# A change to a kernel

A Trainium2 kernel in raw Bass. Each change is traced through the code before it is run; then its result is given, and at the end why.

## The inputs

From the reference program:

~~~python
D_MODEL = 1024
BATCH = 1
SEQ = 256
DEPTH = 2
GRID_W = 64
CTX_LEN = 256
Q_BLOCK = 128
ROPE_BASE = 10000.0
EPS = 1e-6
MLA_HEADS = 8
MLA_NOPE = 64
MLA_ROPE = 32
MLA_QK = MLA_NOPE + MLA_ROPE
MLA_V = 64
MLA_Q_RANK = 384
MLA_KV_RANK = 256
GQA_HEADS = 8
GQA_KV_HEADS = 2
GQA_GROUP = GQA_HEADS // GQA_KV_HEADS
GQA_DIM = 64
FOUR_GROUPS = 4
FOUR_GROUP_DIM = 128
FOUR_WIDTH = FOUR_GROUPS * FOUR_GROUP_DIM
D_FF = 2816
CONV_W = 3
N_BRANCH = 3
KV_COLS = MLA_KV_RANK + MLA_ROPE + 2 * GQA_KV_HEADS * GQA_DIM
Q_COLS = MLA_Q_RANK + GQA_HEADS * GQA_DIM
FOUR_START = KV_COLS + Q_COLS
GATE_START = FOUR_START + FOUR_WIDTH
IN_COLS = GATE_START + N_BRANCH * D_MODEL
A_HEADS = 8
A_HEAD_DIM = 64
A_WIDTH = A_HEADS * A_HEAD_DIM
DILATED_PATTERNS = ((128, 1), (512, 4), (2048, 16))
A_HALF_STEPS = 64
A_BLOCK = 64
REL_BUCKETS = 32
REL_MAX_DISTANCE = 1024
B_HEADS = 4
B_KEY_DIM = 128
B_VAL_DIM = 256
B_K_WIDTH = B_HEADS * B_KEY_DIM
B_V_WIDTH = B_HEADS * B_VAL_DIM
CHUNK = 32
def setup_inputs(seed=0):
    out = dict(first_inputs(seed))
    for name, value in second_inputs(seed + 1).items():
        if name != "x":
            out[name + "_2"] = value
    return out
def setup_inputs(seed=0):
    import zlib
    import numpy as np
    out = dict(_drawn_inputs(seed))
    spreads = {}
    factors = {'ctx': 2.968,
     'b_mod': 3.808,
     'g_norm1': 8.0,
     'g_norm2': 6.056,
     'g_cq': 8.0,
     'g_ckv': 8.0,
     'g_qn_mla': 8.0,
     'g_kn_mla': 8.0,
     'g_qn_gqa': 8.0,
     'g_kn_gqa': 8.0,
     'conv_b': 8.0,
     'gla_gate_up_2': 2.674,
     'gla_gate_bias_2': 7.741,
     'gla_norm_2': 28.764,
     'hgrn_lower_bounds_2': 8.0,
     'hgrn_norm_2': 25.542,
     'rel_bias_2': 8.0}
    for name, (base, spread) in spreads.items():
        noise = np.random.default_rng([zlib.crc32(name.encode()), seed]).standard_normal(out[name].shape)
        drawn = base * np.exp(spread * noise) if base else spread * noise
        out[name] = __import__('jax').numpy.asarray(drawn.astype(out[name].dtype))
    for name, factor in factors.items():
        out[name] = (out[name] * factor).astype(out[name].dtype)
    return out
~~~

## The kernel

This version passes the check below. Parts that the changes do not touch are left out, as marked.

~~~python
from contextlib import ExitStack
import concourse.bass as bass
import numpy as np
from concourse import mybir
F32 = mybir.dt.float32
F32R = mybir.dt.float32r
U32 = mybir.dt.uint32
ALU = mybir.AluOpType
ACT = mybir.ActivationFunctionType
AX = mybir.AxisListType
P = 128
D = 1024
KD = D // P
SEQ = 256
DEPTH = 2
# ... lines 16 to 28 left out
MOD_TILES = MOD // P
# ... lines 30 to 53 left out
COLS = 256
CHUNK8 = KD * COLS
DOWN_ROWS = (6, 6, 5, 5)
AFTER_DOWN = tuple(COLS * k for k in DOWN_ROWS[1:] + (KD,))
OUT_ROWS = 6
GEMM_BANKS = 4
SHEET_ROWS = [109, 88, 109, 88, 52, DEPTH * MOD_TILES, 2 * KD]
T_TAP0, T_TAP1, T_G1, T_G2, T_CKV, T_CQ = 0, 44, 88, 96, 104, 106
T_TAP2, T_CONVB = 0, 44
T_GATE_BIAS, T_GLA, T_HGRN, T_LB = 0, 8, 16, 28
# ... lines 64 to 69 stand in the diff
class Units:
    def __init__(self):
        self.turn, self.made, self.reads = 0, 0, [0] * GEMM_BANKS
        self.loop = None
    def bank(self):
        b = self.turn % GEMM_BANKS
# ... lines 76 to 78 left out
    def event(self):
        self.made += 1
        return self.made_now()
    def made_now(self):
        return self.made if self.loop is None else self.loop[0] * self.loop[1] + self.made
    def reads_now(self, b, back=0):
        n = self.reads[b] - back
        return n if self.loop is None or not self.loop[2][b] else self.loop[0] * self.loop[2][b] + n
    def enter(self, i, banks, events):
        per = [0] * GEMM_BANKS
        for j in range(banks):
            per[(self.turn + j) % GEMM_BANKS] += 1
# ... lines 91 to 97 left out
class Tally:
    def __init__(self, sem):
        self.sem, self.n, self.loop = sem, 0, None
# ... lines 101 to 136 left out
def two_block_kernel(nc, a, out):
    ctx = ExitStack()
    with ctx:
        def sb(name, shape, dt=F32):
            return ctx.enter_context(nc.sbuf_tensor(name, shape, dt))
        def sem(name):
            return ctx.enter_context(nc.semaphore(name))
        pb = [ctx.enter_context(nc.psum_tensor(f"bank{i}", [P, 512], F32)) for i in range(8)]
# ... lines 145 to 151 left out
        sil_c = sb("sil_c", [P, KD, 2])
        mod_t = sb("mod_t", [P, DEPTH, MOD_TILES, 2])
# ... lines 154 to 158 left out
        RAW, SPLIT, ACTS, X = (sum(SIZES[:i]) for i in range(4))
# ... lines 160 to 168 left out
        def rows(n, at, words):
            start, region = [r for r in regions if r[0] <= at][-1]
            return region[0:n, at - start:at - start + words]
        def view(at, *shape):
            return shaped(rows(P, at, int(np.prod(shape))), shape)
# ... lines 174 to 178 left out
            return (rounded(name + "_coarse", at, *shape), rounded(name + "_fine", at + int(np.prod(shape)), *shape))
        raw_w = view(RAW, RING, SLOT)
        w_co, w_fi = parts("weights", SPLIT, PAIRS, SLOT)
        hT = parts("normed", ACTS, KD, 512)
        squares = view(X, 4 * D)
# ... lines 184 to 191 stand in the diff
        diff_sb = rows(HEADS, X + 21136, DIFFS)
        kT = view(SPLIT, 10, 512)
        latq = view(SPLIT + 5120, 3, 512)
        w_uq_sb = view(SPLIT + 6656, 3, 768)
        o_both = rounded("branch_out", X, 4, 2, KD * P).rearrange("p t s (k n) -> p t s k n", k=KD)
# ... lines 197 to 209 left out
        gate_rows = rows(2 * KD, X + 17024, 512)
# ... lines 211 to 238 left out
        lrT = rows(2 * GATE_RANK, X + 24064, SEQ)
        up_sb = shaped(rows(2 * GATE_RANK, X + 16384, 2 * 512), (2, 512))
# ... lines 241 to 250 left out
        gate_dram = nc.dram_tensor("gate_rows", [2 * DEPTH, 2 * KD, P], F32, kind="Internal").ap()
        diff_dram = nc.dram_tensor("bias_by_distance", [HEADS, DIFFS], F32, kind="Internal").ap()
        first_loaded = sem("first_loaded")
        x_loaded, loaded = sem("x_loaded"), sem("loaded")
        landed = [sem(f"weights_landed{i}") for i in range(RING)]
        coarse_ready, fine_ready = sem("coarse_ready"), sem("fine_ready")
# ... lines 257 to 262 stand in the diff
        x_done = sem("x_done")
        roots_ready, xn_ready = sem("roots_ready"), sem("xn_ready")
        h_coarse, h_ready, act_coarse = sem("h_coarse"), sem("h_ready"), sem("act_coarse")
        ukv_loaded, uq_loaded, dft_loaded = sem("ukv_loaded"), sem("uq_loaded"), sem("dft_loaded")
        raw_ready, sq_ready, ssh_ready = sem("raw_ready"), sem("sq_ready"), sem("ssh_ready")
        rsh_ready, nrm_ready = sem("rsh_ready"), sem("nrm_ready")
        scores_done, max_done, exp_done = sem("scores_done"), sem("max_done"), sem("exp_done")
        pT_done, pT_copied, biased = sem("pT_done"), sem("pT_copied"), sem("biased")
        conv_mid, silu_done, m_done = sem("conv_mid"), sem("silu_done"), sem("m_done")
        bias_loaded, up_cleared, up_loaded = sem("bias_loaded"), sem("up_cleared"), sem("up_loaded")
        tri_loaded, ln_loaded, ln_root = sem("tri_loaded"), sem("ln_loaded"), sem("ln_root")
        abs_ready, lng_ready, gate_ready = sem("abs_ready"), sem("lng_ready"), sem("gate_ready")
        d_ready, exps_ready = sem("d_ready"), sem("exps_ready")
        qe_ready, kd_ready, qd_ready = sem("qe_ready"), sem("kd_ready"), sem("qd_ready")
        scan_read, o_sq, y_ready = sem("scan_read"), sem("o_sq"), sem("y_ready")
        f_ready, lb_ready, lb_diff = sem("f_ready"), sem("lb_ready"), sem("lb_diff")
        out_saved = sem("out_saved")
# ... lines 280 to 287 left out
        def _(pe):
# ... lines 289 to 306 left out
            def begin():
                b = u.bank()
                if u.loop is not None or u.reads[b] > 1:
                    pe.wait_ge(bank_read[b], u.reads_now(b, 1))
                return pb[b]
            def end(mm):
                mm.then_inc(gemm_done, 1)
                u.event()
            def evacuated(reads=None):
                for b in range(GEMM_BANKS):
                    if u.reads[b]:
                        pe.wait_ge(bank_read[b], u.reads_now(b) if reads is None else reads[b])
# ... lines 319 to 332 left out
            def transposes(ins, parts_in=P, width=P):
                ps = begin()
                for j, blk in enumerate(ins):
                    w = blk.shape[1]
                    mm = nc.tensor.transpose(ps[0:w, j * width:j * width + parts_in], blk, ident[0:parts_in, 0:parts_in])
                end(mm)
# ... lines 339 to 358 left out
                ps = begin()
                for k in range(k_rows):
                    mm = nc.tensor.matmul(ps[:, 0:n], acts[:, k, t * P:(t + 1) * P], w[:, k, c0:c0 + n],
                                          start=(k == 0), stop=(k == k_rows - 1))
                end(mm)
            def mod_product():
# ... lines 365 to 378 stand in the diff
                    mod_copied.append((b, u.reads[b]))
            def norm(nt, project=False):
                for t in range(nt):
                    seen_next(xn_ready)
                    for half in range(2):
# ... lines 384 to 458 left out
            def heads_loop(heads, score, value, p_sb, pT_sb, keys_of, scores_read, fill, fills, after):
                base = seen[scores_read].n
                seen[scores_read].next(heads)
                for i in range(heads + 3):
                    if i < heads:
# ... lines 464 to 467 left out
                        nc.tensor.matmul(pb[4 + J % 2][:, 0:keys_of(i)[1] * P], q, k, start=True, stop=True).then_inc(scores_done, 1)
                    if 2 <= i < heads + 2:
# ... lines 470 to 473 left out
                        for kt in range(keys_of(i - 2)[1]):
                            mm = nc.tensor.transpose(pb[6 + J % 2][:, kt * P:(kt + 1) * P],
# ... lines 476 to 489 left out
            def gate_transposes():
                evacuated()
                ps = begin()
                for l in range(DEPTH):
                    for use, sec in enumerate((2, 5)):
                        blk = mod_t[:, l, sec * KD:(sec + 1) * KD, :].rearrange("p k s -> p (k s)")
# ... lines 496 to 498 left out
            def fourier(l):
# ... lines 500 to 502 left out
                for j in range(times + 1):
                    if j < times:
                        s, g = divmod(j, FOUR_GROUPS)
                        ps = begin()
                        b = (u.turn - 1) % GEMM_BANKS
# ... lines 508 to 512 left out
                    if j >= 1:
                        b, n = copied[j - 1]
                        pe.wait_ge(bank_read[b], n)
# ... lines 516 to 574 left out
            def ffn_down(l):
                nt = items_of(l)
                made = seen[m_done].n
                with pe.Fori(0, D // COLS) as i:
                    enter_loop(i, nt, 3 + nt, [1] * 4, True)
                    k0, accs = 0, []
                    for part, rows in enumerate(DOWN_ROWS):
                        w = split_weights(rows, COLS)
                        pe.wait_ge(m_done, made + k0 + rows)
                        for t in range(nt):
                            if part == 0:
                                accs.append(begin())
                            mm = token_rows(accs[t][:, 0:COLS], mT_parts, k0, t, w, rows, COLS, part == 0, part == 3)
                            if part == 3:
                                end(mm)
                        if part < 3:
                            end(mm)
                        k0 += rows
# ... lines 593 to 598 stand in the diff
                mod_product()
            pe.wait_ge(loaded, 16 * OTHER_LOADS)
# ... lines 601 to 607 stand in the diff
                norm(4, project=True)
                project(l)
                latents(l)
                heads_prep(l)
                attend(l)
                if l == 0:
# ... lines 614 to 727 left out
            for grp in range(2):
                v = vb[:, :, grp * 512:(grp + 1) * 512]
                for d in range(2):
# ... lines 731 to 734 left out
                    scan_out(d, B_VAL, v, pb[6:8], chained)
# ... lines 736 to 758 left out
        def _(act):
# ... lines 760 to 771 left out
            def take():
                b = u.bank()
                act.wait_ge(gemm_done, u.event())
                return b, pb[b]
            def skip(n=1):
                for _ in range(n):
                    u.bank()
                    u.event()
            def read(ins, b):
                ins.then_inc(bank_read[b], 1)
# ... lines 782 to 786 left out
            def evacuated():
                for b in range(GEMM_BANKS):
                    if u.reads[b]:
                        act.wait_ge(bank_read[b], u.reads_now(b))
            def seen_next(s, by=1):
                act.wait_ge(s, seen[s].next(by))
            def copy_out(dst, m=P, n=512):
                b, ps = take()
                read(nc.scalar.copy(dst, ps[0:m, 0:n]), b)
# ... lines 796 to 821 left out
            def norm(l, second, nt, updates):
# ... lines 823 to 826 left out
                nc.scalar.activation(small[:, 4:4 + nt], small[:, 0:nt], ACT.Sqrt, scale=1.0 / D,
                                     bias=eps[:, 0:1]).then_inc(roots_ready, 1)
# ... lines 829 to 832 left out
                for t in range(nt):
# ... lines 834 to 836 left out
                    for k in range(4):
                        m = nc.scalar.activation(affine[:, t % 2, k, :], ps[:, k * P:(k + 1) * P], ACT.Identity,
                                                 scale=mod_gain[:, l, second, k, t // 2:t // 2 + 1],
                                                 bias=mod_t[:, l, 3 * KD * second + k, t // 2:t // 2 + 1])
# ... lines 841 to 843 left out
                    act.wait_ge(bank_read[b], u.reads_now(b))
# ... lines 845 to 867 left out
            def latents(l):
# ... lines 869 to 879 left out
                nc.scalar.activation(small[:, 24:28], small[:, 16:20], ACT.Sqrt, scale=1.0 / KV_RANK,
                                     bias=eps[:, 0:1]).then_inc(roots_ready, 1)
                nc.scalar.activation(small[:, 28:28 + full], small[:, 20:20 + full], ACT.Sqrt, scale=1.0 / Q_RANK,
                                     bias=eps[:, 0:1]).then_inc(roots_ready, 1)
# ... lines 884 to 891 left out
            def heads_prep(l):
# ... lines 893 to 896 left out
                def roots_of(which, kind):
# ... lines 898 to 900 left out
                    nc.scalar.activation(small[:, 16 + 8 * which:16 + 8 * which + heads], small[:, 8 * which:8 * which + heads],
                                         ACT.Sqrt, scale=scale, bias=eps[:, e:e + 1]).then_inc(rsh_ready, 1)
# ... lines 903 to 914 left out
                for s, (kind, t) in enumerate(tiles):
# ... lines 916 to 926 left out
                    if s + 1 < len(tiles):
                        if tiles[s + 1][0] == "k":
                            skip(2)
                        else:
                            act.wait_ge(nrm_ready, finished + 2 * s + 1)
                            for half in range(2):
                                copy_out(raw[:, half * 384:(half + 1) * 384], n=384)
# ... lines 934 to 946 left out
            def heads_loop(heads, p_sb, pT_sb, keys_of, s_in, fill, fills, after):
                made = []
                for i in range(heads + 2):
                    if i < heads:
# ... lines 951 to 955 left out
                        src = pb[4 + J % 2][:, 0:nk] if s_in is None else s_in[:, J % 2, 0:nk]
                        nc.scalar.activation(p_sb[:, J % 2, 0:nk], src, ACT.Exp, bias=small[:, 48 + J % 4:49 + J % 4],
                                             accum_out=small[:, 52 + J % 4:53 + J % 4]).then_inc(exp_done, 1)
                    if i >= 2:
# ... lines 960 to 964 left out
                        nc.scalar.copy(pT_sb[:, J % 2, 0:nk], pb[6 + J % 2][:, 0:nk]).then_inc(pT_copied, 1)
                    if i in fills:
                        fill()
                    if i >= 2:
                        skip()
                        made.append(u.made)
                        after(i - 2)
            def fourier(l):
                times = items_of(l) // 2 * FOUR_GROUPS
                for j in range(times + 1):
                    if j < times:
                        b, ps = take()
                        read(nc.scalar.copy(pr[:, j % 2, :], ps[:, :]), b)
# ... lines 978 to 980 left out
            def merge(l):
                n = items_of(l) * P
                act.wait_ge(gates_saved, 16)
                with act.Fori(0, KD // 2) as i:
# ... lines 985 to 987 left out
                    for f in range(2):
                        split(SLOT, 4)
                        for br in range(3):
                            if br == 2:
                                u.event()
                                split(SLOT, 3)
                            b, ps = take()
                            b1 = (u.turn - 4) % GEMM_BANKS
                            act.wait_ge(bank_read[b1], u.reads_now(b1))
                            read(nc.scalar.activation(sg[:, br, 0:n], ps[:, 0:n], ACT.Sigmoid), b)
                        skip(3)
                    for c in (u, ring, coarse):
                        c.leave(KD // 2)
            def mix_out(l):
                for c in range(D // COLS):
                    split(CHUNK8)
                    skip(items_of(l))
            def ffn_up(l):
                ns = items_of(l) // 2
                n = items_of(l) * P
                def middle(acc, j, c):
                    b, ps = take()
                    nc.scalar.activation(acc[:, j, 0:n], ps[:, 0:n], ACT.Identity,
                                         scale=cols[:, 2 * l, bass.ds(c + T_TAP1, 1)],
                                         bias=cols[:, 2 * l + 1, bass.ds(c + T_CONVB, 1)]).then_inc(conv_mid, 1)
                    return b, u.reads_now(b)
                def pair(f, used):
# ... lines 1015 to 1018 left out
                    for j, (b, v) in enumerate(taps):
                        act.wait_ge(bank_read[b], v)
# ... lines 1021 to 1035 left out
            def ffn_down(l):
                nt = items_of(l)
                with act.Fori(0, D // COLS) as i:
# ... lines 1039 to 1041 left out
                    for part in range(4):
                        split(AFTER_DOWN[part])
                        if part < 3:
                            u.event()
                    skip(nt)
# ... lines 1047 to 1049 left out
            copy_out(cols[:, C_SHEET, 0:2 * KD], n=2 * KD)
            evacuated()
            nc.scalar.activation(sil_c[:, :, :], cols[:, C_SHEET, 0:2 * KD].rearrange("p (s k) -> p k s", s=2),
                                 ACT.Silu).then_inc(silu_ready, 1)
            act.wait_ge(x_loaded, 32)
            squares_of_x(4)
            skip(FIRST_MOD)
# ... lines 1057 to 1063 stand in the diff
                project(l)
                act.wait_ge(diff_saved, 16)
                latents(l)
                heads_prep(l)
                attend(l)
                if l == 0:
                    mod_chunk(last=True)
                    skip()
# ... lines 1072 to 1085 left out
            def features(func, dst, scale=1.0, following=CHUNK8):
                split(following)
                for j in range(2):
                    b, ps = take()
                    read(nc.scalar.activation(dst(j), ps[:, 0:SEQ], func, scale=scale), b)
            def tokens(dst):
                split(CHUNK8)
                for t in range(2):
                    copy_out(dst[:, t, :], n=COLS)
            def scan_scores():
                b, ps = take()
                read(nc.scalar.copy(kdt[:, :, :], ps[:, :].rearrange("p (k t) -> p k t", k=2 * GROUP)), b)
                skip()
            exps = [0]
            def exponentials(d, unit):
# ... lines 1101 to 1105 left out
                nc.scalar.activation(inv, mid, ACT.Exp, scale=-unit).then_inc(exps_ready, 1)
                nc.scalar.activation(last, last, ACT.Exp, scale=unit).then_inc(exps_ready, 1)
                nc.scalar.activation(ebl[:, d, :], ends, ACT.Exp, scale=unit).then_inc(exps_ready, 1)
                act.wait_ge(exps_ready, n + 1)
                nc.scalar.activation(mid, mid, ACT.Exp, scale=unit).then_inc(exps_ready, 1)
                act.wait_ge(exps_ready, n + 3)
                nc.scalar.activation(run, run, ACT.Exp, scale=unit).then_inc(exps_ready, 1)
            def scan_norm(V, banks, scale):
# ... lines 1114 to 1124 left out
                read(nc.scalar.activation(rsd, ps[:, :], ACT.Sqrt, scale=1.0 / V, bias=eps[:, 3:4]), b)
                seen[y_ready].next()
            def mixer_out(following):
                for c in range(D // COLS):
                    if c > 0:
                        split(OUT_ROWS * COLS)
                    u.event()
# ... lines 1132 to 1135 left out
                    skip(2)
            def layer_norm():
                for t in range(2):
                    seen_next(ln_root)
                    nc.scalar.activation(small[:, 80 + t:81 + t], small[:, 73 + 2 * t:74 + 2 * t], ACT.Sqrt,
                                         bias=eps[:, 3:4]).then_inc(roots_ready, 1)
            turn_x()
            split(CHUNK8)
            copy_out(lrT, 2 * GATE_RANK, SEQ)
# ... lines 1145 to 1149 left out
            skip(2 * B_HEADS)
            for d in range(2):
# ... lines 1152 to 1159 left out
                nc.scalar.activation(zt, zt, ACT.Ln, bias=1.0).then_inc(abs_ready, 1)
# ... lines 1161 to 1170 left out
            def turned_out(i):
                if i % HEADS == HEADS - 1:
                    skip()
# ... lines 1174 to 1178 left out
            for grp in range(2):
                for d in range(2):
# ... lines 1181 to 1183 left out
                    skip(CHUNKS - 1)
# ... lines 1185 to 1188 left out
                scan_norm(B_VAL, pb[6:8], 1.0)
# ... lines 1190 to 1211 left out
            for g in range(C_GROUPS):
# ... lines 1213 to 1217 left out
                skip(CHUNKS - 1)
# ... lines 1219 to 1224 left out
                skip(CHUNKS - 1)
# ... lines 1226 to 1231 left out
                scan_norm(C_DIM, [pb[6 + g % 2]], C_DIM ** -0.5)
# ... lines 1233 to 1235 left out
        def _(dve):
# ... lines 1237 to 1243 left out
            def take():
                b = u.bank()
                dve.wait_ge(gemm_done, u.event())
                return b, pb[b]
            def skip(n=1):
                for _ in range(n):
                    u.bank()
                    u.event()
            def read(ins, b):
                ins.then_inc(bank_read[b], 1)
# ... lines 1254 to 1258 left out
            def link(ins):
                step(ins)
                settle()
            def evacuated():
                for b in range(GEMM_BANKS):
                    if u.reads[b]:
                        dve.wait_ge(bank_read[b], u.reads_now(b))
            def seen_next(s, by=1):
                dve.wait_ge(s, seen[s].next(by))
            def copy_out(dst, m=P, n=512):
                b, ps = take()
                read(nc.vector.tensor_copy(dst, ps[0:m, 0:n]), b)
# ... lines 1271 to 1276 left out
            def fine_of(acts, k0, k, t0, t):
                b, ps = take()
                seen_next(act_coarse)
                read(nc.vector.tensor_tensor(acts[1][:, k0:k0 + k, t0:t0 + t],
                                             ps[:, 0:k * t].rearrange("p (k t) -> p k t", k=k),
                                             acts[0][:, k0:k0 + k, t0:t0 + t].bitcast(F32), ALU.subtract), b)
            def split_here(parts, src):
                link(nc.vector.tensor_copy(parts[0], src))
                return nc.vector.tensor_tensor(parts[1], src, parts[0].bitcast(F32), ALU.subtract)
            def later():
                b = u.bank()
                return b, u.event()
            def made(unit):
                dve.wait_ge(gemm_done, unit[1])
                return unit[0], pb[unit[0]]
            def mod_out(unit, l, c, n):
                b, ps = made(unit)
# ... lines 1294 to 1300 stand in the diff
                noted[0] += 1
                return units if last else units + [later()]
            def mod_chunk(units=None, last=False):
                units = units or mod_units(last)
                if filled[0] > FIRST_MOD:
                    mod_out(units[0], *divmod(filled[0] - 1, MOD_CHUNKS), 1)
                if not last:
# ... lines 1308 to 1314 stand in the diff
                return nc.vector.scalar_tensor_tensor(out=mod_gain[:, l, second, :, :], in0=mod_t[:, l, sec * KD:(sec + 1) * KD, :],
                                                      scalar=1.0, in1=gain, op0=ALU.add, op1=ALU.mult)
            def norm(l, second, nt):
                seen_next(roots_ready)
                link(nc.vector.reciprocal(small[:, 8:8 + nt], small[:, 4:4 + nt]))
                used = []
# ... lines 1321 to 1330 left out
                if not second:
                    fine(CHUNK8)
                    skip()
            def norm_out(l, t, second, used):
                skip()
                b, ps = take()
                used.append(u.made)
                if t >= 1 and not second:
                    skip()
                for k in range(4, 8):
                    m = nc.vector.tensor_scalar(affine[:, t % 2, k, :], ps[:, (k - 4) * P:(k - 3) * P],
                                                mod_gain[:, l, second, k, t // 2:t // 2 + 1],
                                                mod_t[:, l, 3 * KD * second + k, t // 2:t // 2 + 1], ALU.mult, ALU.add)
                    if k < 7:
                        step(m)
                read(m, b)
                dve.wait_ge(bank_read[b], u.reads_now(b))
                settle()
                at = slice(t * P, (t + 1) * P)
                link(nc.vector.tensor_copy(hT[0][:, 4:8, at], affine[:, t % 2, 4:8, :]))
# ... lines 1351 to 1353 left out
            def project(l):
                full = items_of(l)
                for c in range(COLS, AT_GATE, COLS):
# ... lines 1357 to 1359 left out
                    for t in range(4):
                        m = n if t < full else min(n, KV_COLS - c)
                        if m > 0 and t % 2 == 1:
                            copy_out(proj[:, t, c:c + m], n=m)
                        elif m > 0:
                            skip()
            def latents(l):
# ... lines 1367 to 1370 left out
                link(nc.vector.reciprocal(small[:, 60:60 + full], small[:, 28:28 + full]))
                used = []
                def turned(t):
                    skip()
                    if t < full:
# ... lines 1376 to 1381 left out
                        read(m, b)
# ... lines 1383 to 1396 left out
            def heads_prep(l):
                tiles = prep_tiles(l)
                def sums_of(which, kind):
                    heads, d = (GQA_HEADS_OF[kind], GQA_DIM) if which else (HEADS, MLA_QK)
                    seen_next(sq_ready)
                    nc.vector.tensor_reduce(small[:, 8 * which:8 * which + heads],
                                            nrm[which][:, 0:heads * d].rearrange("p (h d) -> p h d", h=heads),
                                            AX.X, ALU.add).then_inc(ssh_ready, 1)
                def finish(which, kind, t):
# ... lines 1406 to 1413 left out
                    link(nc.vector.reciprocal(small[:, 64:64 + heads], small[:, 16 + 8 * which:16 + 8 * which + heads]))
                    rr = small[:, 64:64 + heads].rearrange("p (h o) -> p h o", o=1).to_broadcast([P, heads, d])
                    gb = gain.rearrange("p (o d) -> p o d", o=1).to_broadcast([P, heads, d])
                    link(nc.vector.tensor_tensor(out, src, rr, ALU.mult))
                    m = nc.vector.tensor_tensor(out, out, gb, ALU.mult)
                    if t < 2:
                        link(m)
# ... lines 1421 to 1426 left out
                        link(nc.vector.tensor_tensor(rb, part, table(1), ALU.mult))
                        step(nc.vector.tensor_tensor(part[:, :, 0, :], ra[:, :, 0, :], rb[:, :, 1, :], ALU.subtract))
                        m = nc.vector.tensor_tensor(part[:, :, 1, :], ra[:, :, 1, :], rb[:, :, 0, :], ALU.add)
                    m.then_inc(nrm_ready, 1)
                rv = raw.rearrange("p (h d) -> p h d", h=8)
                def raw_keys(t, units):
                    for half, unit in enumerate(units):
                        b, ps = made(unit)
# ... lines 1435 to 1437 left out
                        read(nc.vector.tensor_copy(proj[:, t, at:at + 256].rearrange("p (h d) -> p h d", h=4),
# ... lines 1439 to 1441 left out
                products = [later() for _ in range(2)]
                chunk = None
                for s, (kind, t) in enumerate(tiles):
                    if kind == "k":
                        raw_keys(t, products)
                    if s:
                        finish(1, *tiles[s - 1])
                        skip(-(-GQA_HEADS_OF[tiles[s - 1][0]] // 4))
# ... lines 1450 to 1452 left out
                    if s + 1 < len(tiles):
                        products = [later() for _ in range(2)]
# ... lines 1455 to 1474 left out
            def heads_loop(heads, keys_of, dst, bias, fill, fills, after):
                for i in range(heads + 3):
                    if i < heads:
# ... lines 1478 to 1480 left out
                        src = pb[4 + J % 2][:, 0:keys_of(i)]
                        if bias is not None:
                            if i >= 2:
                                dve.wait_ge(exp_done, J - 2)
                            nc.vector.scalar_tensor_tensor(out=s_sb[:, J % 2, :], in0=src, scalar=A_DIM ** -0.5, in1=bias(i),
                                                           op0=ALU.mult, op1=ALU.add).then_inc(biased, 1)
# ... lines 1487 to 1489 left out
                        nc.vector.tensor_reduce(small[:, 48 + J % 4:49 + J % 4], src, AX.X, ALU.max,
                                                negate=True).then_inc(max_done, 1)
                    if i >= 3:
                        b, ps = take()
                        J = n_max[0] - 3 if i < heads else n_max[0] - (heads + 2 - i)
                        link(nc.vector.reciprocal(small[:, 84 + J % 4:85 + J % 4], small[:, 52 + J % 4:53 + J % 4]))
                        read(nc.vector.tensor_scalar(dst(i - 3), ps[:, 0:64],
# ... lines 1497 to 1500 left out
            def fourier(l):
                times = items_of(l) // 2 * FOUR_GROUPS
                for j in range(times + 1):
                    if j < times:
                        skip()
# ... lines 1506 to 1508 left out
            def merge(l):
                n = items_of(l) * P
                with dve.Fori(0, KD // 2) as i:
# ... lines 1512 to 1514 left out
                    for f in range(2):
                        fine(SLOT)
                        sigmoids = []
                        for br in range(3):
                            b = u.bank()
                            u.event()
                            sigmoids.append((b, u.reads_now(b)))
                        u.event()
                        fine(SLOT)
                        y = y_sum[:, f, 0:n]
                        for br in range(3):
                            b, ps = take()
                            dve.wait_ge(bank_read[sigmoids[br][0]], sigmoids[br][1])
                            dst = tmp[:, br - 1, 0:n] if br else y
                            read(nc.vector.tensor_tensor(dst, sg[:, br, 0:n], ps[:, 0:n], ALU.mult), b)
                            dve.wait_ge(bank_read[b], u.reads_now(b))
                            if br:
                                link(nc.vector.tensor_tensor(y, y, dst, ALU.add))
# ... lines 1533 to 1537 left out
            def add_to_x(use, t, c, s, b, ps, k):
                gates, pieces = gate_b[use], piece[use]
                read(nc.vector.tensor_tensor(pieces[:, k % 2, :], ps[:, 0:COLS], gates[:, s, bass.ds(c, COLS)], ALU.mult), b)
                dve.wait_ge(bank_read[b], u.reads_now(b))
                xs = x_tok[:, t, bass.ds(c, COLS)]
                nc.vector.tensor_tensor(xs, xs, pieces[:, k % 2, :], ALU.add).then_inc(x_done, 1)
# ... lines 1544 to 1552 left out
            def ffn_up(l):
                ns = items_of(l) // 2
                n = items_of(l) * P
                def taps(f, acc, j):
# ... lines 1557 to 1560 left out
                    link(nc.vector.scalar_tensor_tensor(out=a_s[:, :, 1:SEQ], in0=u_s[:, :, 0:SEQ - 1],
                                                        scalar=cols[:, 2 * l, bass.ds(f + T_TAP0, 1)],
                                                        in1=a_s[:, :, 1:SEQ], op0=ALU.mult, op1=ALU.add))
                    read(nc.vector.scalar_tensor_tensor(out=a_s[:, :, 0:SEQ - 1], in0=u_s[:, :, 1:SEQ],
                                                        scalar=cols[:, 2 * l + 1, bass.ds(f + T_TAP2, 1)],
                                                        in1=a_s[:, :, 0:SEQ - 1], op0=ALU.mult, op1=ALU.add), b)
                    return b
                def pair(f):
# ... lines 1569 to 1572 left out
                    for j in range(2):
                        b = taps(f + j + KF, conv_v, j)
                        dve.wait_ge(bank_read[b], u.reads_now(b))
# ... lines 1576 to 1592 left out
            def ffn_down(l):
                nt = items_of(l)
                with dve.Fori(0, D // COLS) as i:
                    u.enter(i, nt, 3 + nt)
                    coarse.enter(i, 4)
                    for part in range(4):
                        fine(AFTER_DOWN[part])
                        if part < 3:
                            u.event()
                    dve.wait_ge(gates_loaded, 16 * GATE_LOADS[2 * l + 1])
                    for t in range(nt):
                        b, ps = take()
                        add_to_x(1, t, i * COLS, t // 2, b, ps, t)
                    for c in (u, coarse):
# ... lines 1607 to 1622 stand in the diff
            read(nc.vector.tensor_copy(diff_sb, ps[0:HEADS, 0:DIFFS]), b)
            dve.wait_ge(bank_read[b], u.reads_now(b))
            dve.wait_ge(loaded, 16 * OTHER_LOADS)
            nc.vector.tensor_tensor(diff_sb, diff_sb, lncount_sb, ALU.add).then_inc(diff_ready, 1)
            dve.wait_ge(x_loaded, 32)
            for l in range(DEPTH):
# ... lines 1629 to 1635 left out
                if l == 0:
                    mod_chunk(last=True)
                    copy_out(gate_rows, 2 * KD)
# ... lines 1639 to 1654 left out
            link(nc.vector.memset(resets, 1.0))
# ... lines 1656 to 1660 left out
            def chunk(following=CHUNK8, units=2):
                fine(following)
                skip(units)
            scans = [0]
            def decays(d, g):
# ... lines 1666 to 1669 left out
                if d == 0:
                    link(nc.vector.tensor_tensor_scan(run, resets, g, 0.0, ALU.mult, ALU.add))
                else:
                    link(nc.vector.tensor_tensor_scan(run[:, ::-1], resets, g[:, ::-1], 0.0, ALU.mult, ALU.add))
# ... lines 1674 to 1683 left out
            def scan_scores(d):
                skip()
                b, ps = take()
                mask = tri[:, d, :].rearrange("p (o t) -> p o t", o=1).to_broadcast([P, 2 * GROUP, P])
                read(nc.vector.copy_predicated(sTm[:, d, :, :], mask, ps[:, :].rearrange("p (k t) -> p k t", k=2 * GROUP)), b)
            def scan_states(d, V, scan):
                dve.wait_ge(exps_ready, 5 * scan + 3)
                for s, c in enumerate(chunk_order(d)[:-1]):
                    b, ps = take()
                    n = GROUP * V
                    if s == 0:
                        read(nc.vector.tensor_copy(states[:, 0, 0:n], ps[:, 0:n]), b)
                    else:
                        for h in range(GROUP):
                            m = nc.vector.scalar_tensor_tensor(out=states[:, s, h * V:(h + 1) * V],
                                                               in0=states[:, s - 1, h * V:(h + 1) * V],
                                                               scalar=ebl[:, d, h * CHUNKS + c:h * CHUNKS + c + 1],
                                                               in1=ps[:, h * V:(h + 1) * V], op0=ALU.mult, op1=ALU.add)
                            if h < GROUP - 1:
                                step(m)
                        read(m, b)
                    dve.wait_ge(bank_read[b], u.reads_now(b))
            def roots():
                b = u.bank()
                u.event()
                return b, u.reads_now(b)
            def scan_norm(V, f0, gain0, gates, root):
                nv = V // P
                units = GROUP * nv
                dve.wait_ge(bank_read[root[0]], root[1])
                link(nc.vector.reciprocal(rsd, rsd))
# ... lines 1715 to 1726 left out
            def mixer_out(following):
                for c in range(D // COLS):
                    if c > 0:
                        fine(OUT_ROWS * COLS)
                    u.event()
# ... lines 1732 to 1735 left out
                    for t in range(2):
                        b, ps = take()
                        xs = x_tok[:, t, c * COLS:(c + 1) * COLS]
                        read(nc.vector.scalar_tensor_tensor(out=xs, in0=xs, scalar=DEEPNORM_ALPHA, in1=ps[:, 0:COLS],
                                                            op0=ALU.mult, op1=ALU.add), b)
# ... lines 1741 to 1745 left out
            def layer_norm(l):
                settle()
                dve.wait_ge(ln_loaded, 32 * (l + 1))
                for t in range(2):
                    nc.vector.bn_aggr(small[:, 72 + 2 * t:74 + 2 * t], small[:, 16 + 12 * t:28 + 12 * t]).then_inc(ln_root, 1)
                    seen_next(roots_ready)
                    link(nc.vector.reciprocal(small[:, 82 + t:83 + t], small[:, 80 + t:81 + t]))
                    xs = x_tok[:, t, :]
                    link(nc.vector.tensor_scalar(xs, xs, small[:, 72 + 2 * t:73 + 2 * t], small[:, 82 + t:83 + t],
                                                 ALU.subtract, ALU.mult))
                    link(nc.vector.tensor_tensor(xs, xs, lnb[:, 0, :], ALU.mult))
                    nc.vector.tensor_tensor(xs, xs, lnb[:, 1, :], ALU.add).then_inc(x_done, 1)
# ... lines 1758 to 1773 left out
            def turned_out(i):
# ... lines 1775 to 1779 left out
                dve.wait_ge(bank_read[b], u.reads_now(b))
# ... lines 1781 to 1821 left out
            def forget(g):
                c = c_in[g % 2]
                evacuated()
                for d in range(2):
# ... lines 1826 to 1830 left out
                    nc.vector.tensor_scalar(c[:, C_K + d, :], c[:, C_G + d, :], -1.0, 1.0, ALU.mult, ALU.add).then_inc(f_ready, 1)
# ... lines 1832 to 1875 left out
        def _(pool):
# ... lines 1877 to 1880 left out
            def rows(sheet, at, ap, n):
                load(sheets[at:at + n, sheet, :], ap.rearrange("(k p) -> k p", p=P))
# ... lines 1883 to 1986 left out
        def _(sp):
# ... lines 1988 to 2017 left out
            for l in range(DEPTH):
# ... lines 2019 to 2040 left out
                rows = np.cumsum((0,) + DOWN_ROWS).tolist()
# ... lines 2042 to 2113 left out
~~~

## The check

Each version is built for the chip and then run in the instruction-level simulator with its race detector on. The run must end, and the outputs must be finite and agree with the reference within bounds. A version can fail by a data race, a semaphore race, a deadlock, NaN or inf, wrong values, a read of memory that it has not written, or a refusal by the build. The simulator fills memory that was never written with NaN and refuses most reads of bytes that still belong to an earlier tile.

## Change 1, to the kernel above

~~~diff
--- before.py
+++ after.py
@@ -64,6 +64,8 @@
 C_SHEET = len(SHEET_ROWS) - 1
 FIRST_MOD = 2 * D // COLS
 MOD_CHUNKS = MOD // COLS
+MOD_STRIPS = 4
+MOD_ROWS = 32 * (MOD_STRIPS - 1) + 2
 MOD_FILLS = [16 * t + i for t in range(4) for i in (1, 3, 6, 8, 11, 13)]
 FIRST_LOADS, OTHER_LOADS = 3, 35
 X_UPDATES = 48
@@ -184,8 +186,8 @@
         xn = view(X + 4096, 2, D)
         affine = view(X + 6144, 2, KD, P)
         sheets = view(X + 16000, len(SHEET_ROWS), P)
-        first_rows = rows(2, X + 8192, 2 * D)
-        mod_row = rows(2, X + 24192, COLS)
+        first_rows = rows(MOD_ROWS, X + 8192, 2 * D)
+        mod_row = rows(MOD_ROWS, X + 24192, COLS)
         onehot_sb = rows(BUCKETS, X + 20096, DIFFS)
         rel_sb = rows(BUCKETS, X + 20608, HEADS)
         lncount_sb = rows(HEADS, X + 20624, DIFFS)
@@ -257,6 +259,7 @@
         gemm_done = sem("gemm_done")
         bank_read = [sem(f"bank_read{i}") for i in range(GEMM_BANKS)]
         dve_done, act_done = sem("dve_done"), sem("act_done")
+        banks_cleared = sem("banks_cleared")
         silu_ready, diff_ready, diff_saved = sem("silu_ready"), sem("diff_ready"), sem("diff_saved")
         mid_ready, mid_coarse = sem("mid_ready"), sem("mid_coarse")
         mod_ready, gates_saved, gates_loaded = sem("mod_ready"), sem("gates_saved"), sem("gates_loaded")
@@ -365,14 +368,16 @@
                 w = weights()[:, 0:CHUNK8].rearrange("p (k n) -> p k n", k=KD)
                 ps = begin()
                 for k in range(KD):
-                    mm = nc.tensor.matmul(ps[0:2, 0:COLS], sil_c[:, k, :], w[:, k, :], start=(k == 0), stop=(k == KD - 1))
+                    strip = 32 * (k % MOD_STRIPS)
+                    mm = nc.tensor.matmul(ps[strip:strip + 2, 0:COLS], sil_c[:, k, :], w[:, k, :],
+                                          start=(k < MOD_STRIPS), stop=(k >= KD - MOD_STRIPS))
                 end(mm)
                 release()
             mod_copied = []
             def mod_chunk(last=False):
                 if mod_copied:
                     pe.wait_ge(bank_read[mod_copied[-1][0]], mod_copied[-1][1])
-                    transposes([mod_row[:, m * P:(m + 1) * P] for m in range(2)], parts_in=2, width=2)
+                    transposes([mod_row[:, m * P:(m + 1) * P] for m in range(2)], parts_in=MOD_ROWS)
                 if not last:
                     mod_product()
                     b = (u.turn - 1) % GEMM_BANKS
@@ -593,6 +598,7 @@
                     leave_loop(D // COLS)
                 seen[m_done].next(KF)
             pe.wait_ge(first_loaded, 16 * FIRST_LOADS)
+            pe.wait_ge(banks_cleared, GEMM_BANKS)
             transposes([sheets[0:2 * KD, C_SHEET, :]], parts_in=2 * KD)
             pe.wait_ge(silu_ready, 1)
             for _ in range(FIRST_MOD):
@@ -601,7 +607,8 @@
             for s in range(C_SHEET):
                 transposes([sheets[0:SHEET_ROWS[s], s, :]], parts_in=SHEET_ROWS[s])
             evacuated()
-            transposes([first_rows[:, m * P:(m + 1) * P] for m in range(2 * FIRST_MOD)], parts_in=2, width=2)
+            for c in range(FIRST_MOD // 2):
+                transposes([first_rows[:, m * P:(m + 1) * P] for m in range(4 * c, 4 * c + 4)], parts_in=MOD_ROWS)
             ps = begin()
             end(nc.tensor.matmul(ps[0:HEADS, 0:DIFFS], rel_sb, onehot_sb, start=True, stop=True))
             for l in range(DEPTH):
@@ -1057,7 +1064,7 @@
             [ring.next() for _ in range(FIRST_MOD)]
             for s in range(C_SHEET):
                 copy_out(cols[:, s, 0:SHEET_ROWS[s]], n=SHEET_ROWS[s])
-            skip(2)
+            skip(FIRST_MOD // 2 + 1)
             updates = 0
             for l in range(DEPTH):
                 norm(l, 0, 4, updates)
@@ -1294,7 +1301,9 @@
                 at = slice(2 * c, 2 * (c + n))
                 bias = cols[:, 5, l * MOD_TILES + 2 * c:l * MOD_TILES + 2 * (c + n)]
                 bias = bias.rearrange("p (m s) -> p m s", s=1).to_broadcast([P, 2 * n, 2])
-                read(nc.vector.tensor_tensor(mod_t[:, l, at, :], ps[:, 0:4 * n].rearrange("p (m s) -> p m s", s=2), bias, ALU.add), b)
+                strips = ps[:, 0:2 * n * P].rearrange("p (m j r) -> p m r j", m=2 * n, j=MOD_STRIPS)[:, :, 0:2, :]
+                link(nc.vector.tensor_reduce(mod_t[:, l, at, :], strips, AX.X, ALU.add))
+                read(nc.vector.tensor_tensor(mod_t[:, l, at, :], mod_t[:, l, at, :], bias, ALU.add), b)
             filled, noted = [FIRST_MOD], [FIRST_MOD]
             def mod_units(last=False):
                 units = [later()] if noted[0] > FIRST_MOD else []
@@ -1308,7 +1317,7 @@
                     slots[0] += 1
                     filled[0] += 1
                     b, ps = made(units[-1])
-                    read(nc.vector.tensor_copy(mod_row, ps[0:2, 0:COLS]), b)
+                    read(nc.vector.tensor_copy(mod_row, ps[0:MOD_ROWS, 0:COLS]), b)
             def gains(l, second):
                 sec, g = (4, T_G2) if second else (1, T_G1)
                 gain = cols[:, 2 * l, g:g + KD].rearrange("p (k s) -> p k s", s=1).to_broadcast([P, KD, 2])
@@ -1607,16 +1616,19 @@
                         c.leave(D // COLS)
                 n_x[0] += (D // COLS - 1) * nt
                 slots[0] += 4 * (D // COLS - 1)
+            for b in range(GEMM_BANKS):
+                nc.vector.memset(pb[b][:, 0:COLS], 0.0).then_inc(banks_cleared, 1)
             for j, e in enumerate((EPS, MLA_QK * EPS, GQA_DIM * EPS, LN_EPS)):
                 step(nc.vector.memset(eps[:, j:j + 1], e))
             nc.vector.memset(small[:, 95:96], 0.0).then_inc(mid_ready, 1)
             skip()
             for c in range(FIRST_MOD):
                 slots[0] += 1
-                copy_out(first_rows[:, c * COLS:(c + 1) * COLS], 2, COLS)
+                copy_out(first_rows[:, c * COLS:(c + 1) * COLS], MOD_ROWS, COLS)
             skip(C_SHEET)
             evacuated()
-            mod_out(later(), 0, 0, FIRST_MOD)
+            for c in range(0, FIRST_MOD, 2):
+                mod_out(later(), 0, c, 2)
             evacuated()
             gains(0, 0).then_inc(mod_ready, 1)
             b, ps = take()
~~~

### Trace

1. The diff, in order.
 - Constants: `MOD_STRIPS` = 4, `MOD_ROWS` = 32*3+2 = 98.
 - `first_rows` and `mod_row` grow from 2 to 98 partitions at the same words.
 - A new semaphore, `banks_cleared`.
 - `mod_product` spreads its K steps over output partitions 0, 32, 64 and 96.
 - `mod_chunk` on PE transposes 98 rows at column pitch 128.
 - PE waits for `banks_cleared` >= 4 before its first transpose.
 - The single `first_rows` transpose unit becomes four units.
 - ACT skips `FIRST_MOD // 2 + 1` units instead of 2.
 - `mod_out` reduces four strips out of PSUM, then adds the bias in place.
 - DVE copies 98 rows into `mod_row` and `first_rows`.
 - DVE clears columns 0:256 of `pb[0..3]`, and calls `mod_out` four times in the prologue.

2. Strip arithmetic. KD = 8, so k = 0,1,2,3 write partitions 0:2, 32:34, 64:66, 96:98 with start true. k = 4..7 write the same four places with start false and stop true. Does the start at k = 1 wipe the partial sum of k = 0? By the Trainium skill's PSUM page, the first matmul clears bits over the bank times the 32-partition quadrants it writes. Each strip owns its own quadrant, so k = 4 finds its bits set and adds to k = 0. The four open groups are independent.

3. Legality of the strips. `sil_c` is F32 by its declaration and `sil_c[:, k, :]` is [128, 2]; the output start of 0/32/64/96 is what the skill's TensorE page names for column tiles. All four use every row of the array, so they are not different row tiles writing one bank. `end(mm)` increments on k = 7. Does that cover k = 4..6 in other column tiles? The TensorE page states that matmuls complete in program order, concurrent tiles included, so one increment on the last suffices.

4. Who writes rows 2..31, 34..63 and 66..95 of the banks before DVE copies `ps[0:98, 0:256]`? The new loop `nc.vector.memset(pb[b][:, 0:COLS], 0.0).then_inc(banks_cleared, 1)` covers all 128 partitions and columns 0:256 of the four GEMM banks. PE holds at `pe.wait_ge(banks_cleared, GEMM_BANKS)` ahead of its first PSUM write. The memsets sit at the head of the printed DVE stream, and wait on nothing from PE. Four increments meet 4, with no other incrementer shown. The fp32 memset to PSUM is a legal DVE write. No unwritten read, no cycle.

5. What do the gap rows hold? Unit 0 transposes 16 sheet rows into bank 0, so columns 0:16 of all partitions hold finite values; later, during attention, the gaps hold remains of other products. A transpose against `ident[0:98, 0:98]` puts the gap rows and the wanted rows in separate columns. The gap rows themselves land in columns r = 2..31 of the first three strip groups. Are those read? `[:, :, 0:2, :]` takes only r = 0 and 1. Stale values are dropped.

6. Transpose extents. Block j writes `ps[0:128, j*128 : j*128+98]`. Four blocks end at 3*128+98 = 482, inside 512 words. The view `p (m j r) -> p m r j` with n = 2 spans 512 words: m = 4, j = 4, so r = 32. The read element is column m*128 + 32j + r, at most 384+97 = 481, written. For n = 1 it spans 256 words, with m = 2, and the same 32-word strips. Columns 98..127 of a block are never named. The reduction over j leaves [P, 2n, 2], matching `mod_t[:, l, at, :]`, whose `at` is 2n long. The PSUM operand is the only tensor input of the reduce, and the add reads SBUF alone, so DVE's one-PSUM-input limit holds.

7. Prologue chunk mapping. FIRST_MOD = 2048/256 = 8; `first_rows` has 2048 columns, 16 blocks. PE units c = 0..3 cover blocks 0..3, 4..7, 8..11, 12..15. DVE calls use c = 0, 2, 4, 6, giving `at` 0:4, 4:8, 8:12, 12:16. First, middle and last agree, and bias columns follow the same slice.

8. Unit counts. PE after the sheets: 4 transposes plus the `rel_sb` product = 5. ACT: 8//2+1 = 5. DVE: four `later()` plus the printed `take()` behind `b, ps = take()` for `diff_sb` = 5. All three counters advance by 5 banks and 5 events. Earlier, 1 + 8 + C_SHEET units are unchanged on each engine.

9. The bank turn from here on is shifted by 3 mod 4. Could a fixed bank number break? Printed users take `u.bank()`, `(u.turn - 1) % GEMM_BANKS`, `(u.turn - 4) % GEMM_BANKS` or saved pairs, and `enter` computes per-bank counts from `self.turn`. The attention banks 4..7 are outside the rotation. Part of `enter` and `leave` is left out; what is printed adapts to any turn.

10. Release of the bank in `mod_out`. The reduce reads `ps`; `link` is a step plus settle, so the add starts after the reduce is complete. `read(...)` hangs `bank_read[b]` on the add, after both. One increment per unit, as PE expects. The in-place add reads `mod_t` after the settle, so the same-engine hazard is closed too. Later consumers wait through `evacuated()` or `bank_read`, thus on the final value.

11. `first_rows` on more partitions: X+8192 to X+10240. `affine` ends at X+6144+2048 = X+8192 exactly; `sheets` begins at X+16000. Does a 98-row tile now meet something the 2-row tile missed? `rows` always begins at partition 0, so tensors it makes in those words already overlapped rows 0 and 1. Accesses that start at a higher partition could sit in left-out lines, which show nothing here. DVE writes all eight pieces and PE's `evacuated()` precedes the four transposes.

12. `mod_row` at X+24192 spans 256 words. `lrT` at X+24064 overlaps it, but its printed first write comes after both first-block layers, and already shared rows 0 and 1. Reuse in a fill: DVE calls `mod_out(units[0], ...)`, which waits for the transpose of the old row, before copying the new one. On PE, `pe.wait_ge(bank_read[...])` precedes the transpose. The larger copy keeps that chain.

13. Is any chip engine reading a mod bank beside DVE's 98-row copy? A mod unit has one reader, and PE's reuse in `begin()` waits for the previous read of that bank. The memsets precede all of PE's writes. No bank conflict appears.

14. Weighing. Counts, columns and quadrants all agree. The riskiest new access is DVE's read of the gap rows in `ps[0:MOD_ROWS, 0:COLS]`, closed by the memsets and `pe.wait_ge(banks_cleared, GEMM_BANKS)`. What remains is left-out storage neighbours and bank rotation code. The forecast is a pass.

Verdict before the run: it passes the check (chance of passing: 83 in 100).

### Result

The version passed the check. It also gave the right result on a Trainium2 chip.

## Why change 1 passed

A near version failed with a data race:

~~~text
RaceCondition: Single-core race (core 0)
READ(mod_t) without proper synchronization with prior op WRITE(mod_t) which is DVE instruction #537, but this READ is only synchronized with DVE instructions through #536.
Prior Instruction I-14609 : DVE TensorTensor wait:S[bank_read3]>=66 out=[dt.float32@mod_t_set+188:[[192, 128], [1, 4]]] in=[dt.float32@mod_t_set+188:[[192, 128], [1, 4]], dt.float32@cols_set+639:[[763, 128], [1, 2], [0, 2]]] op=AluOpType.add  update:S[dve_done]++1
[cut]
~~~

From that version to this one:

~~~diff
--- before.py
+++ after.py
@@ -1293,5 +1293,5 @@
             def later():
                 b = u.bank()
-                return b, u.event(), u.reads_now(b)
+                return b, u.event()
             def made(unit):
                 dve.wait_ge(gemm_done, unit[1])
@@ -1303,7 +1303,6 @@
                 bias = bias.rearrange("p (m s) -> p m s", s=1).to_broadcast([P, 2 * n, 2])
                 strips = ps[:, 0:2 * n * P].rearrange("p (m j r) -> p m r j", m=2 * n, j=MOD_STRIPS)[:, :, 0:2, :]
-                read(nc.vector.tensor_reduce(mod_t[:, l, at, :], strips, AX.X, ALU.add), b)
-                dve.wait_ge(bank_read[b], unit[2])
-                link(nc.vector.tensor_tensor(mod_t[:, l, at, :], mod_t[:, l, at, :], bias, ALU.add))
+                link(nc.vector.tensor_reduce(mod_t[:, l, at, :], strips, AX.X, ALU.add))
+                read(nc.vector.tensor_tensor(mod_t[:, l, at, :], mod_t[:, l, at, :], bias, ALU.add), b)
             filled, noted = [FIRST_MOD], [FIRST_MOD]
             def mod_units(last=False):
~~~

The easiest place to break was the semaphore on the last write of `mod_t` in `mod_out`. The strips first go into `mod_t` by `tensor_reduce`, then the bias is added in place, so the final value appears one instruction after the PSUM read. Here the reduce carries `link`, which steps and settles before the add, and the add carries `read(..., b)`, so `bank_read[b]` rises only when `mod_t` is final. Waiters in the code use that semaphore, among them DVE's own `evacuated()` before `gains(0, 0)`, and PE's `evacuated()` in `gate_transposes`.

The near version put `read` on the reduce and `link` on the add. Its bank count then rose after the reduce, before the bias add. The message names that add: a DVE TensorTensor waiting on `bank_read3` >= 66, writing `mod_t`, updating `dve_done`. A READ of `mod_t` was synchronized only through instruction #536, while the add is #537. That fits a reader that waited on a bank count, with #536 likely the reduce; the message does not name the reader. The deciding rule comes from the message and code: a wait does not cover an instruction that comes after the one that makes the increment on the same engine. The strips also hold: by the Trainium skill's PSUM page, `first_mm` clears per bank and quadrant, so four groups in four quadrants are independent.

The trace in hindsight. The forecast was right. Step 10 decided it: the reduce is settled, and `bank_read[b]` sits on the add, which is exactly where the near version differs. Steps 2, 4 and 6 recount correctly: quadrants 0, 32, 64, 96; memsets over columns 0:256; highest element read 384 + 96 + 1 = 481, last column written 481. Step 8's five units per engine also agree.

Step 11, "so tensors it makes in those words already overlapped rows 0 and 1", shows shared words, not that the times of use are ordered; the neighbours there and in step 12 rest on left-out lines, as does step 9 on `enter`. The result settles those doubts, and the chip run gave the right result.

To carry over. When one instruction that released a bank becomes two, check that the semaphore later readers of the result wait on is raised by the last write of that result or by a later compute instruction of the same engine, not by the last read of the bank, and that the two are ordered on their own engine.
